# Attention, cross-attention, mixture of experts, recurrent mixing and gated FFN layers

A Trainium2 kernel in raw Bass, and a series of changes to it. Each change is traced through the code, then its result is given.

The kernel runs attention, cross-attention, a mixture of experts, a recurrent mixer, an FFN and a closing gate over 256 tokens of width 1024. The sync engine streams the weights as numbered units into a ring of `RING = 3` slots; for each unit the scalar engine makes a high part, the vector engine a low part, and the tensor engine multiplies with both. The semaphores `landed`, `hi_ready`, `lo_ready` and `unit_done` count these steps in unit order, and runtime loops over experts, heads and FFN steps compute their thresholds from the loop index. PSUM banks are passed between the tensor engine and the two readers by further semaphores. `fin_g` and `p_in` lie in memory that the recurrent buffers used, so the gpsimd engine loads them only when `x_rnn` has reached 2.

## The inputs

The reference program's inputs, by name, type and shape:

~~~text
x: float32 [1, 256, 1024]
mem: float32 [1, 256, 1024]
positions: int32 [1, 256]
attn_norm_g: float32 [1, 1024]
w_in: float32 [1, 1024, 2496]
mla_q_norm_g: float32 [1, 256]
mla_w_uq: float32 [1, 256, 768]
mla_kv_norm_g: float32 [1, 128]
mla_w_ukv: float32 [1, 128, 1024]
mla_q_qk_g: float32 [1, 192]
mla_k_qk_g: float32 [1, 192]
ret_gn_g: float32 [1, 512]
w_out: float32 [1, 1024, 1024]
cross_norm_g: float32 [1, 1024]
mem_norm_g: float32 [1, 1024]
cross_w_q: float32 [1, 1024, 1024]
cross_w_kv: float32 [1, 1024, 2048]
cross_q_qk_g: float32 [1, 256]
cross_k_qk_g: float32 [1, 256]
cross_w_o: float32 [1, 1024, 1024]
moe_norm_g: float32 [1, 1024]
router_w_group: float32 [1, 1024, 4]
router_b_group: float32 [1, 4]
router_w_expert: float32 [1, 1024, 32]
router_b_expert: float32 [1, 32]
expert_w_gate: float32 [1, 32, 1024, 256]
expert_w_up: float32 [1, 32, 1024, 256]
expert_w_down: float32 [1, 32, 256, 1024]
p_2: float32 [1, 1, 256, 256]
g_mix_2: float32 [1, 1024]
w_in_2: float32 [1, 1024, 7168]
conv4_w_2: float32 [1, 4, 1024]
conv4_b_2: float32 [1, 1024]
w_rg_r_2: float32 [1, 4, 256, 256]
b_rg_r_2: float32 [1, 4, 256]
w_rg_i_2: float32 [1, 4, 256, 256]
b_rg_i_2: float32 [1, 4, 256]
lru_lambda_2: float32 [1, 1024]
conv3_w_2: float32 [1, 3, 1024]
w_out_2: float32 [1, 1024, 1024]
g_ffn_2: float32 [1, 1024]
w_gate_up_2: float32 [1, 1024, 5632]
w_down_2: float32 [1, 2816, 1024]
g_ple_2: float32 [1, 1024]
w_ple_gate_2: float32 [1, 1024, 1024]
w_ple_2: float32 [1, 256, 1024]
g_final_2: float32 [1024]
~~~

## The kernel

This version passes the check below. Parts that the changes do not touch are left out, as marked.

~~~python
from contextlib import ExitStack
import numpy as np
import concourse.bass as bass
from concourse import mybir
F32 = mybir.dt.float32
F32R = mybir.dt.float32r
I32 = mybir.dt.int32
ALU = mybir.AluOpType
ACT = mybir.ActivationFunctionType
AX = mybir.AxisListType.X
P = 128
D = 1024
T = 2
KD = D // P
EPS = 1e-6
SLOT = 2048
RING = 3
HEADS = 4
NOPE, ROPE, QK = 128, 64, 192
CROSS = 256
GROUPS, PER_GROUP = 4, 8
EXPERTS = GROUPS * PER_GROUP
FF = 256
D_FF = 2816
STEPS_FFN = D_FF // FF
RET = 128
NEG = -1e30
VEC_ROWS = (4 + 3 + 4) * KD
def constants():
    ident = np.eye(P, dtype=np.float32)
    i = np.arange(P)
    mask = np.zeros((P, 2 * P), np.float32)
    mask[:, P:] = np.where(i[None, :] <= i[:, None], 0.0, NEG)
    j, q = np.arange(P)[:, None], np.arange(2 * P)[None, :]
    decay = []
    for h in range(HEADS):
# ... lines 37 to 43 left out
MAGIC = 1.5 * 2.0 ** 23
PI_BELOW = 3.1415925
HEAD_LINKS = 15
CONST_COLS = P + 2 * P + HEADS * 2 * P + 96 + PER_GROUP
def two_pi_parts():
    left, parts = 2 * np.pi, []
    for _ in range(3):
        unit = 2.0 ** (np.floor(np.log2(left)) - 7)
        parts.append(float(np.floor(left / unit) * unit))
        left -= parts[-1]
    return parts + [float(np.float32(left))]
def build(nc, a, out):
    with ExitStack() as ctx:
        program(nc, a, out, ctx)
def program(nc, a, out, ctx):
    def sb(name, shape, dt=F32):
        return ctx.enter_context(nc.sbuf_tensor(name, shape, dt))
    sems = {}
    def sem(name):
        if name not in sems:
            sems[name] = ctx.enter_context(nc.semaphore(name))
        return sems[name]
    bank = [ctx.enter_context(nc.psum_tensor(f"bank{b}", [P, 512], F32)) for b in range(8)]
# ... lines 67 to 84 left out
    MEM_G, ATTN_G, CROSS_G, MOE_G, MIX_G, FFN_G, PLE_G = range(7)
# ... lines 86 to 123 left out
    arena = attention_memory.enter_context(nc.sbuf_tensor("arena", [P, arena_words], F32))
    taken = [0]
    def part(words):
        at = taken[0]
        taken[0] += words
        assert taken[0] <= arena_words, taken[0]
        return arena[:, at:at + words]
# ... lines 131 to 159 left out
    def rb(name, shape, dt=F32):
        return recurrent_memory.enter_context(nc.sbuf_tensor(name, shape, dt))
    xpad = rb("xpad", [P, 2, 259])
    cpad = rb("cpad", [P, 2, 258])
    y_sq, y_in, y_tanh, c_in, q_inv, decay_a, u_in, states, gr_tanh, gc_tanh, merged = (
        rb(n, [P, 512]) for n in ("y_sq", "y_in", "y_tanh", "c_in", "q_inv", "decay_a", "u_in", "states", "gr_tanh",
                                  "gc_tanh", "merged"))
    rx, conv3, r_tanh, tau, i_tanh, root_tau = (
        rb(n, [P, 2, 256]) for n in ("rx", "conv3", "r_tanh", "tau", "i_tanh", "root_tau"))
    rx_hi, rx_lo = rb("rx_hi", [P, 512], F32R), rb("rx_lo", [P, 512], F32R)
    mT_hi, mT_lo = rb("mT_hi", [P, KD, 2 * P], F32R), rb("mT_lo", [P, KD, 2 * P], F32R)
    recurrent_memory.close()
    embed, ple_gate = sb("embed", [P, T, D]), sb("ple_gate", [P, T, D])
    fin_g = sb("fin_g", [P, D])
    p_in = sb("p_in", [P, T, 256])
    def columns(w, c0, n, h):
        return w.rearrange("(p k) n -> p k n", k=KD)[:, 4 * h:4 * h + 4, c0:c0 + n], 4 * n
# ... lines 177 to 180 left out
    U_LAT = len(before)
    before += [columns(w_in, 0, 448, h) for h in range(2)]
    U_RQ = len(before)
    for c in range(3):
        before += [columns(w_in, 448 + 512 * c, 512, h) for h in range(2)]
    U_RK, U_RV, U_UQ = U_RQ + 2, U_RQ + 4, U_RQ + 6
    before.append((a["mla_w_uq"][0].rearrange("(p k) n -> p (k n)", k=2), 1536))
    before.append((a["mla_w_ukv"][0], 1024))
    U_UKV, U_RG = U_UQ + 1, U_UQ + 2
    before += [columns(w_in, 448 + 512 * 3, 512, h) for h in range(2)]
    U_OUT = len(before)
    U_CQ, U_CO = U_OUT + 4, U_OUT + 8
# ... lines 193 to 195 left out
    U_MOE = len(before)
    U_HEADS = U_MOE + 3 * EXPERTS
    UNITS_HEAD = 9
    U_OUT2 = U_HEADS + UNITS_HEAD * HEADS
    U_FFN = U_OUT2 + 4
    U_PLE = U_FFN + 3 * STEPS_FFN
    U_END = U_PLE + 5
# ... lines 203 to 209 left out
    def cols_of(u):
        if u < U_MOE:
            return before[u][1]
        return 2048
    def count(u0, per=0, i=0):
        return i * per + u0 if per else u0
    def slot_uses(u0, per=0, i=0):
        return i * (16 * per // RING) + 16 * (u0 // RING + 1) if per else 16 * (u0 // RING + 1)
    landed = [sem(f"weights_landed{s}") for s in range(RING)]
    hi_ready, lo_ready, unit_done = sem("w_hi_ready"), sem("w_lo_ready"), sem("unit_done")
    def load_unit(sp, src, cols, u0, per=0, i=0):
        if u0 >= RING:
            sp.wait_ge(hi_ready, count(u0 - RING + 1, per, i))
            sp.wait_ge(lo_ready, count(u0 - RING + 1, per, i))
        s = u0 % RING
        dst = stage[:, s, 0:cols]
        if len(src.shape) == 3:
            dst = dst.rearrange("p (k n) -> p k n", k=src.shape[1])
        sp.dma_start(dst, src).then_inc(landed[s], 16)
    def split_hi(act, cols, u0, per=0, i=0):
        s = u0 % RING
        act.wait_ge(landed[s], slot_uses(u0, per, i))
        if u0 >= RING:
            act.wait_ge(unit_done, count(u0 - RING + 1, per, i))
        nc.scalar.activation(w_hi[:, s, 0:cols], stage[:, s, 0:cols], ACT.Copy).then_inc(hi_ready, 1)
    def split_lo(dve, cols, u0, per=0, i=0):
        s = u0 % RING
        dve.wait_ge(hi_ready, count(u0 + 1, per, i))
        nc.vector.tensor_tensor(w_lo[:, s, 0:cols], stage[:, s, 0:cols], w_hi[:, s, 0:cols].bitcast(F32),
                                ALU.subtract).then_inc(lo_ready, 1)
# ... lines 240 to 252 left out
    def to_fill(pe, name):
        b, g = where[name]
        if g:
            pe.wait_ge(freed[b - 4], g)
        return bank[b]
    def fills(ins, name):
        ins.then_inc(filled[where[name][0] - 4], 1)
    def product(eng, name):
        b, g = where[name]
        eng.wait_ge(filled[b - 4], g + 1)
        return bank[b]
    def frees(ins, name):
        ins.then_inc(freed[where[name][0] - 4], 1)
    def been_read(eng, name):
        b, g = where[name]
        eng.wait_ge(freed[b - 4], g + 1)
    def row(v):
        return v.rearrange("(o n) -> o n", o=1)
    small_loads = [(const[:], a["const"])]
    for n, g in enumerate(("mem_norm_g", "attn_norm_g", "cross_norm_g", "moe_norm_g", "g_mix_2", "g_ffn_2", "g_ple_2")):
        small_loads.append((norm_g[:, n], a[g][0].rearrange("(p k) -> p k", k=KD)))
    small_loads += [
# ... lines 275 to 281 left out
        (kvn_g[:], a["mla_kv_norm_g"][0].rearrange("(p k) -> p k", k=1)),
        (gn_g[:], a["ret_gn_g"].to_broadcast([P, 512])),
        (r_bias[:, 0:GROUPS], a["router_b_group"].to_broadcast([P, GROUPS])),
        (r_bias[:, GROUPS:], a["router_b_expert"].to_broadcast([P, EXPERTS])),
        (r_w[:, 0:KD * GROUPS], a["router_w_group"][0].rearrange("(p k) n -> p (k n)", k=KD)),
        (r_w[:, KD * GROUPS:], a["router_w_expert"][0].rearrange("(p k) n -> p (k n)", k=KD)),
    ]
    for n, g in enumerate(("mla_q_qk_g", "mla_k_qk_g")):
        small_loads.append((nope_g[:, n:n + 1], a[g][0, 0:NOPE].rearrange("(p k) -> p k", k=1)))
        small_loads.append((rope_g[:, n], a[g][:, NOPE:QK].to_broadcast([P, ROPE])))
    for n, g in enumerate(("cross_q_qk_g", "cross_k_qk_g")):
        for k in range(2):
# ... lines 294 to 299 left out
    def pair(c):
        return bank[2 * (c % 2):2 * (c % 2) + 2]
    signalled = [c for c in range(C_GATE + 2) if not (C_OUT <= c < C_CQ or C_CO <= c < C_PLE)]
    def chunk_read(eng, c):
        eng.wait_ge(chunk_freed[c % 2], sum(d % 2 == c % 2 for d in signalled if d <= c))
    def flat3(v):
        return v.rearrange("p k t -> p (k t)")
    def copy_half(eng, name, j, dst, scale):
        b = product(eng, name)
        return nc.scalar.activation(dst, b[:, 256 * j:256 * j + 256], ACT.Copy, scale=scale)
    def up_done(base, e):
        return base + 2 if isinstance(e, int) and e == 0 else e * 3 + (base + 1)
    def routing(dve, then):
        tt, ts, stt = nc.vector.tensor_tensor, nc.vector.tensor_scalar, nc.vector.scalar_tensor_tensor
        def scratch(n, width):
            return route[:, n, 0:T * width].rearrange("p (t e) -> p t e", t=T)
        def over(v, n):
            return v.to_broadcast([P, T, n])
        def largest(dst, src):
            then(nc.vector.tensor_reduce(dst.rearrange("p t o -> p (t o)"), src, AX, ALU.max))
        def total(dst, src):
            then(nc.vector.tensor_reduce(dst.rearrange("p t o -> p (t o)"), src, AX, ALU.add))
        def first_of_largest(dst, src, best, n):
            weight = first_weight[:, 0:n].unsqueeze(1).to_broadcast([P, T, n])
            largest(best, src)
            then(tt(dst, src, over(best, n), ALU.is_equal))
            then(tt(dst, dst, weight, ALU.mult))
            largest(best, dst)
            then(tt(dst, dst, over(best, n), ALU.is_equal))
        def pick(dst, src, wide):
            then(tt(wide, src, group_hot.unsqueeze(3).to_broadcast([P, T, GROUPS, PER_GROUP]), ALU.mult))
            then(nc.vector.tensor_reduce(dst, wide.rearrange("p t g e -> p t e g"), AX, ALU.add))
        been_read(dve, "router")
# ... lines 333 to 337 left out
        then(tt(diffs[:, :, 0:GROUPS], g_logit, over(best, GROUPS), ALU.subtract))
        then(tt(biased, g_logit, r_bias[:, 0:GROUPS].unsqueeze(1).to_broadcast([P, T, GROUPS]), ALU.add))
        first_of_largest(group_hot, biased, best, GROUPS)
        wide_ = route[:, 3].rearrange("p (t g e) -> p t g e", t=T, g=GROUPS)
        mine, bias = scratch(4, PER_GROUP), scratch(5, PER_GROUP)
        pick(mine, e_logit, wide_)
        pick(bias, r_bias[:, GROUPS:].rearrange("p (g e) -> p g e", g=GROUPS).unsqueeze(1).to_broadcast([P, T, GROUPS, PER_GROUP]), wide_)
        largest(best, mine)
        tt(diffs[:, :, GROUPS:], mine, over(best, PER_GROUP), ALU.subtract).then_inc(sem("route_diffs"), 1)
# ... lines 347 to 360 left out
        total(g_weight, ge)
        total(best, ee)
        then(nc.vector.reciprocal(best, best))
        then(tt(ee, ee, over(best, PER_GROUP), ALU.mult))
        then(tt(ee, ee, hot1, ALU.mult))
        total(best, ee)
        then(nc.vector.reciprocal(best, best))
        then(tt(ee, ee, over(best, PER_GROUP), ALU.mult))
        then(tt(ee, ee, over(g_weight, PER_GROUP), ALU.mult))
        then(ts(ee, ee, 0.5, None, ALU.mult))
        then(tt(gates[:].rearrange("p t (g e) -> p t g e", g=GROUPS), ee.unsqueeze(2).to_broadcast([P, T, GROUPS, PER_GROUP]),
                group_hot.unsqueeze(3).to_broadcast([P, T, GROUPS, PER_GROUP]), ALU.mult))
    block = ctx.enter_context(nc.Block())
    @block.sync
    def _(sp):
        sp.dma_start(xs[:], a["mem"][0].rearrange("(t p) d -> p t d", p=P)).then_inc(sem("mem_loaded"), 16)
        load_unit(sp, *before[0], 0)
        load_unit(sp, *before[1], 1)
        sp.dma_start(x[:], a["x"][0].rearrange("(t p) d -> p t d", p=P)).then_inc(sem("x_loaded"), 16)
        for u in range(2, U_MOE):
            load_unit(sp, *before[u], u)
        def swiglu_loads(gate_of, up_of, down_of, base, steps):
            load_unit(sp, gate_of(0), 2048, base)
            load_unit(sp, up_of(0), 2048, base + 1)
            with sp.Fori(0, steps - 1) as i:
                load_unit(sp, gate_of(i + 1), 2048, base + 2, 3, i)
                load_unit(sp, up_of(i + 1), 2048, base + 3, 3, i)
                load_unit(sp, down_of(i), 2048, base + 4, 3, i)
            load_unit(sp, down_of(steps - 1), 2048, base + 3 * steps - 1)
        def expert(w, k):
            rows = a[w][0].rearrange("e (p k) n -> e p (k n)", k=k)
            return lambda e: rows[bass.ds(e, 1)].rearrange("e p n -> p (e n)")
        swiglu_loads(expert("expert_w_gate", KD), expert("expert_w_up", KD), expert("expert_w_down", 2), U_MOE, EXPERTS)
        w_in2 = a["w_in_2"][0].rearrange("(p k) n -> p k n", k=KD)
        rg = [a[w][0].rearrange("h (k p) n -> h p k n", k=2) for w in ("w_rg_r_2", "w_rg_i_2")]
        with sp.Fori(0, HEADS) as h:
            for j, group in enumerate((0, 1, 3, 4, 2)):
                load_unit(sp, w_in2[:, :, bass.ds(h * 256 + group * D, 256)], 2048, U_HEADS + j, UNITS_HEAD, h)
            for j in range(2):
                src = rg[j][bass.ds(h, 1)].rearrange("h p k n -> p (h k) n")
                load_unit(sp, src, 512, U_HEADS + 5 + j, UNITS_HEAD, h)
            for j, group in enumerate((5, 6)):
                load_unit(sp, w_in2[:, :, bass.ds(h * 256 + group * D, 256)], 2048, U_HEADS + 7 + j, UNITS_HEAD, h)
        for n, unit in enumerate(middle):
            load_unit(sp, *unit, U_OUT2 + n)
        gu2 = a["w_gate_up_2"][0].rearrange("(p k) n -> p k n", k=KD)
        down2 = a["w_down_2"][0].rearrange("(c p k) n -> c p (k n)", k=2, p=P)
        swiglu_loads(lambda c: gu2[:, :, bass.ds(c * FF, FF)], lambda c: gu2[:, :, bass.ds(c * FF + D_FF, FF)],
                     lambda c: down2[bass.ds(c, 1)].rearrange("c p n -> p (c n)"), U_FFN, STEPS_FFN)
        for n, unit in enumerate(last):
            load_unit(sp, *unit, U_PLE + n)
        for t in range(T):
            sp.wait_ge(sem("result"), t + 1)
            sp.dma_start(out[0].rearrange("(t p) d -> p t d", p=P)[:, t], xs[:, t]).then_inc(sem("stored"), 16)
        sp.wait_ge(sem("stored"), 16 * T)
    @block.gpsimd
    def _(pool):
        nc.gpsimd.memset(half[:], 0.5).then_inc(sem("half_set"), 1)
        pool.wait_ge(sem("x_rnn"), 2)
        pool.dma_start(fin_g[:], row(a["g_final_2"]).to_broadcast([P, D])).then_inc(sem("last_loaded"), 16)
        pool.dma_start(p_in[:], a["p_2"][0, 0].rearrange("(t p) n -> p t n", p=P)).then_inc(sem("last_loaded"), 16)
    @block.scalar
    def _(act):
        for dst, src in small_loads:
            act.dma_start(dst, src).then_inc(sem("constants_loaded"), 16)
        chain = [0]
        def then(ins):
            chain[0] += 1
            ins.then_inc(sem("act_chain"), 1)
            act.wait_ge(sem("act_chain"), chain[0])
        split = [0]
        def splits_to(u):
            while split[0] < u:
                split_hi(act, cols_of(split[0]), split[0])
                split[0] += 1
        def square_sums(src, junk, name):
            for t in range(T):
                nc.scalar.activation(junk[:, t], src[:, t], ACT.Square, accum_out=sums[:, t:t + 1]).then_inc(sem(name + "_sums"), 1)
        def root(dst, src, inverse_ready, n=1):
            act.wait_ge(sem(inverse_ready), n)
            return nc.scalar.activation(dst, src, ACT.Sqrt)
        def scaled(src, name):
            then(root(rstd[:], inverse[:], name + "_inverse"))
            for t in range(T):
                nc.scalar.activation(xs[:, t], src[:, t], ACT.Copy, scale=rstd[:, t:t + 1]).then_inc(sem(name + "_scaled"), 1)
        def high_parts(name, gain):
            for n in range(4):
                b = product(act, f"{name}{n}")
                if gain is None:
                    ins = nc.scalar.activation(xT_hi[:, 2 * n:2 * n + 2].rearrange("p k t -> p (k t)"), b[:, :], ACT.Copy)
                else:
                    for j in range(2):
                        k = 2 * n + j
                        ins = nc.scalar.activation(xT_hi[:, k], b[:, 256 * j:256 * j + 256], ACT.Copy, scale=norm_g[:, gain, k:k + 1])
                ins.then_inc(sem(name + "_hi"), 1)
        def norm(src, ready, name, gain):
            for s, n in ready:
                act.wait_ge(sem(s), n)
            square_sums(src, xs, name)
            scaled(src, name)
            high_parts(name, gain)
        def head_squares(src_of, n, width, name):
            for m in range(n):
                ins = nc.scalar.activation(flat3(hidden[:])[:, 0:width], src_of(m), ACT.Square, accum_out=head_sums[:, m:m + 1])
                if m < n - 1:
                    then(ins)
            ins.then_inc(sem(name + "_sums"), 1)
        def copy_to(dst, name, rows=P, **kw):
            b = product(act, name)
            n = int(np.prod(dst.shape[1:]))
            src = b[0:rows, 0:n]
            if len(dst.shape) == 3:
                src = src.rearrange("p (k n) -> p k n", k=dst.shape[1])
            return nc.scalar.activation(dst, src, ACT.Copy, **kw)
# ... lines 475 to 527 left out
        root(lat_rstd[:], lat_inv[:], "lat_inverse").then_inc(sem("lat_rstd"), 1)
        def wide_copy(c, u, dst, name=None):
            act.wait_ge(unit_done, u + 1)
            for t in range(T):
                ins = nc.scalar.activation(dst[:, t], pair(c)[t][:, :], ACT.Copy)
            ins.then_inc(chunk_freed[c % 2], 1)
# ... lines 534 to 584 left out
        for n in range(3):
            frees(copy_to(probsT[:, 512 * n:512 * n + 512], f"pT{n}"), f"pT{n}")
        high_parts("cat", None)
        splits_to(U_CQ + 2)
        norm(x, [("x_attn", 2)], "crossq", CROSS_G)
# ... lines 590 to 609 left out
        for n in range(4):
            frees(copy_to(c_probsT[:, n // 2, 2 * (n % 2):2 * (n % 2) + 2], f"cp{n}"), f"cp{n}")
        high_parts("catc", None)
        splits_to(U_MOE + 2)
        norm(x, [("x_cross", 2)], "moe", MOE_G)
# ... lines 615 to 619 left out
            def tanhs(e):
                act.wait_ge(unit_done, up_done(base, e))
                for t in range(T):
                    nc.scalar.activation(silu_t[:, t], bank[4 + t][:, 0:FF], ACT.Tanh, scale=0.5).then_inc(sem(name + "_tanh"), 1)
            def high(e):
                act.wait_ge(sem(name + "_turned"), e + 1)
                nc.scalar.activation(aT_hi[:].rearrange("p k t -> p (k t)"), bank[6][:, :], ACT.Copy).then_inc(sem(name + "_aT_hi"), 1)
            def step(i, first=False):
                if not first:
                    split_hi(act, SLOT, base + 1, 3, i)
                split_hi(act, SLOT, base + 2, 3, i)
                tanhs(i)
                split_hi(act, SLOT, base + 3, 3, i)
                high(i)
# ... lines 634 to 644 left out
        with act.Fori(0, HEADS) as h:
            def unit(j):
                split_hi(act, 512 if j in (5, 6) else SLOT, U_HEADS + j, UNITS_HEAD, h)
            def done(j):
                act.wait_ge(unit_done, h * UNITS_HEAD + (U_HEADS + j + 1))
            def blocks(b):
                return b[:, :].rearrange("p (f t) -> p f t", f=2)
# ... lines 652 to 656 left out
            nc.scalar.activation(y_sq[:], bank[1][:, :], ACT.Square)
            nc.scalar.activation(y_in[:], bank[1][:, :], ACT.Copy).then_inc(sem("y_copied"), 1)
            act.wait_ge(sem("conv4_done"), h + 1)
            nc.scalar.activation(rx_hi[:], rx[:].rearrange("p f t -> p (f t)"), ACT.Copy).then_inc(sem("rx_hi"), 1)
            unit(4)
            done(2)
            nc.scalar.activation(c_in[:], bank[2][:, :], ACT.Copy).then_inc(sem("c_copied"), 1)
            act.wait_ge(sem("gelu_inner"), h + 1)
            nc.scalar.activation(y_tanh[:], y_sq[:], ACT.Tanh, scale=float(np.sqrt(2 / np.pi))).then_inc(sem("gelu_tanh"), 1)
# ... lines 666 to 669 left out
            for f in range(2):
                nc.scalar.activation(r_tanh[:, f], blocks(bank[7])[:, f], ACT.Tanh, scale=0.5,
                                     bias=half_br[:, bass.ds(h * 2 + f, 1)]).then_inc(sem("r_tanh"), 1)
            act.wait_ge(sem("r_tanh"), h * 2 + 2)
            for f in range(2):
                nc.scalar.activation(tau[:, f], r_tanh[:, f], ACT.Tanh, scale=softplus2[:, bass.ds(h * 2 + f, 1)],
                                     bias=softplus2[:, bass.ds(h * 2 + f, 1)]).then_inc(sem("tau"), 1)
            unit(8)
            done(6)
            for f in range(2):
                nc.scalar.activation(i_tanh[:, f], blocks(bank[0])[:, f], ACT.Tanh, scale=0.5,
                                     bias=half_bi[:, bass.ds(h * 2 + f, 1)]).then_inc(sem("i_tanh"), 1)
            act.wait_ge(sem("tau"), h * 2 + 2)
            nc.scalar.activation(root_tau[:], tau[:], ACT.Sqrt).then_inc(sem("root_tau"), 1)
            split_hi(act, SLOT, U_HEADS + 9, UNITS_HEAD, h)
            split_hi(act, SLOT, U_HEADS + 10, UNITS_HEAD, h)
            done(7)
            nc.scalar.activation(gr_tanh[:], bank[5][:, :], ACT.Tanh, scale=0.5).then_inc(sem("gr_tanh"), 1)
            done(8)
            nc.scalar.activation(gc_tanh[:], bank[6][:, :], ACT.Tanh, scale=0.5).then_inc(sem("gc_tanh"), 1)
            act.wait_ge(sem("merged"), h + 1)
            nc.scalar.activation(flat3(mT_hi[:])[:, bass.ds(h * 512, 512)], merged[:], ACT.Copy, scale=0.5).then_inc(sem("mT_hi"), 1)
        split[0] = U_OUT2 + 2
        splits_to(U_FFN + 2)
        norm(x, [("x_rnn", 2)], "ffn", FFN_G)
        swiglu("ffn", U_FFN, STEPS_FFN)
        split[0] = U_PLE
# ... lines 697 to 714 left out
    def _(dve):
        chain = [0]
        def then(ins):
            chain[0] += 1
            ins.then_inc(sem("dve_chain"), 1)
            dve.wait_ge(sem("dve_chain"), chain[0])
        split = [0]
        def splits_to(u):
            while split[0] < u:
                split_lo(dve, cols_of(split[0]), split[0])
                split[0] += 1
        tt, ts, stt = nc.vector.tensor_tensor, nc.vector.tensor_scalar, nc.vector.scalar_tensor_tensor
        def inverse_of(dst, src, width, ready, n, signal):
            dve.wait_ge(sem(ready), n)
            then(ts(dst, src, 1.0 / width, EPS, ALU.mult, ALU.add))
            nc.vector.reciprocal(dst, dst).then_inc(sem(signal), 1)
        def low_half(name, j, lo, hi, gain):
            b = bank[where[name][0]]
            return stt(lo, b[:, 256 * j:256 * j + 256], gain, hi.bitcast(F32), ALU.mult, ALU.subtract)
        def low_parts(name, gain):
            for n in range(4):
                dve.wait_ge(sem(name + "_hi"), n + 1)
                b = bank[where[f"{name}{n}"][0]]
                if gain is None:
                    ins = tt(flat3(xT_lo[:, 2 * n:2 * n + 2]), b[:, :], flat3(xT_hi[:, 2 * n:2 * n + 2]).bitcast(F32), ALU.subtract)
                else:
# ... lines 741 to 744 left out
        def norm(name, gain):
            inverse_of(inverse[:], sums[:], D, name + "_sums", T, name + "_inverse")
            low_parts(name, gain)
        def rope(src, dst, lo, hi, ta, tb):
            n = hi - lo
            cos, sin = (trig[:, w, :, lo:hi].unsqueeze(2).to_broadcast([P, T, HEADS, n]) for w in (0, 1))
            x1, x2 = src[:, :, :, 0:n], src[:, :, :, n:2 * n]
            tt(dst[:, :, :, 0:n], x1, cos, ALU.mult)
# ... lines 753 to 757 left out
        def heads4(v, d):
            return v.rearrange("p (t h d) -> p t h d", t=T, d=d)
# ... lines 760 to 764 left out
        for t in range(T):
            ins = ts(angle[:, 0, 96 * t:96 * t + 96], inv_freq, pos_f[:, t:t + 1], None, ALU.mult)
        then(ins)
        then(ts(angle[:, 3], angle[:, 0], float(np.float32(1 / (2 * np.pi))), MAGIC, ALU.mult, ALU.add))
        then(ts(angle[:, 3], angle[:, 3], MAGIC, None, ALU.subtract))
        for piece in two_pi_parts():
            then(stt(angle[:, 0], angle[:, 3], -piece, angle[:, 0], ALU.mult, ALU.add))
# ... lines 772 to 776 left out
        y, z, w, s = (lam_t[:, n] for n in (1, 2, 3, 4))
        then(ts(z, y, 2.0, None, ALU.add))
        then(nc.vector.reciprocal(z, z))
        then(tt(z, z, y, ALU.mult))
        then(tt(w, z, z, ALU.mult))
        then(ts(s, w, 1.0 / 19, None, ALU.mult))
        for n in range(8, 0, -1):
            then(stt(s, s, 1.0 / (2 * n + 1), w, ALU.add, ALU.mult))
        then(stt(s, s, 1.0, z, ALU.add, ALU.mult))
        then(ts(softplus2[:], lam, -1.0, 0.0, ALU.mult, ALU.max))
        then(stt(softplus2[:], s, 2.0, softplus2[:], ALU.mult, ALU.add))
        then(ts(softplus2[:], softplus2[:], 2.0, None, ALU.mult))
        ts(half_br, half_br, 0.5, None, ALU.mult)
        then(ts(half_bi, half_bi, 0.5, None, ALU.mult))
        dve.wait_ge(sem("router_hi"), 1)
        tt(r_lo[:], r_w[:], r_hi[:].bitcast(F32), ALU.subtract).then_inc(sem("router_lo"), 1)
# ... lines 793 to 795 left out
        for m in range(8):
            part_ = k_cross[:, m // 4, 256 * (m % 4):256 * (m % 4) + 256]
            ins = ts(part_, part_, head_rstd[:, m:m + 1], None, ALU.mult)
        ins.then_inc(sem("kc_scaled"), 1)
        splits_to(U_LAT + 2)
# ... lines 801 to 807 left out
        for t in range(T):
            ts(latent[:, t, 0:256], latent[:, t, 0:256], lat_rstd[:, t:t + 1], None, ALU.mult)
            ins = ts(latent[:, t, 256:384], latent[:, t, 256:384], lat_rstd[:, 2 + t:3 + t], None, ALU.mult)
        ins.then_inc(sem("lat_scaled"), 1)
# ... lines 812 to 888 left out
        then(nc.vector.tensor_reduce(top[:, 4:8], scores[:, 512:1536].rearrange("p (h k) -> p h k", h=4), AX, ALU.max))
        ts(neg_top[:, 0:8], top[:, 0:8], -(QK ** -0.5), None, ALU.mult).then_inc(sem("masked"), 1)
        dve.wait_ge(sem("exped"), 8)
        then(nc.vector.reciprocal(exp_inv[:, 0:8], exp_sum[:, 0:8]))
# ... lines 893 to 899 left out
        def add_chunks(chunk, u, signal):
            for c in range(2):
                dve.wait_ge(unit_done, u + 2 * c + 2)
                for t in range(T):
                    dst = x[:, t, 512 * c:512 * c + 512]
                    ins = tt(dst, dst, pair(chunk + c)[t][:, :], ALU.add)
                ins.then_inc(sem(signal), 1)
# ... lines 907 to 915 left out
        for n in range(4):
            b = product(dve, f"cs{n}")
            then(nc.vector.tensor_reduce(top[:, 2 * n:2 * n + 2], b[:, :].rearrange("p (h k) -> p h k", h=2), AX, ALU.max))
            ts(neg_top[:, 2 * n:2 * n + 2], top[:, 2 * n:2 * n + 2], -(CROSS ** -0.5), None, ALU.mult).then_inc(sem("cross_top"), 1)
        for n in range(4):
            been_read(dve, f"cs{n}")
# ... lines 922 to 935 left out
            def hiddens(e):
                for t in range(T):
                    dve.wait_ge(sem(name + "_tanh"), e * 2 + (t + 1))
                    stt(silu_g[:, t], silu_t[:, t], 1.0, bank[4 + t][:, 0:FF], ALU.add, ALU.mult).then_inc(sem(name + "_silu"), 1)
                for t in range(T):
                    dve.wait_ge(sem(name + "_silu"), e * 2 + (t + 1))
                    stt(hidden[:, t], bank[4 + t][:, FF:2 * FF], gate_of(t, e), silu_g[:, t], ALU.mult, ALU.mult)\
                        .then_inc(sem(name + "_hidden"), 1)
            def low(e):
                dve.wait_ge(sem(name + "_aT_hi"), e + 1)
                tt(flat3(aT_lo[:]), bank[6][:, :], flat3(aT_hi[:]).bitcast(F32), ALU.subtract).then_inc(sem(name + "_aT_lo"), 1)
            def step(i, first=False):
                if not first:
                    split_lo(dve, SLOT, base + 1, 3, i)
                split_lo(dve, SLOT, base + 2, 3, i)
                hiddens(i)
                split_lo(dve, SLOT, base + 3, 3, i)
                low(i)
# ... lines 954 to 960 left out
        def add_down(last_unit, signal):
            dve.wait_ge(unit_done, last_unit + 1)
            for n in range(4):
                dst = x[:, n % 2, 512 * (n // 2):512 * (n // 2) + 512]
                tt(dst, dst, bank[n][:, :], ALU.add).then_inc(sem(signal), 1)
# ... lines 966 to 973 left out
        with dve.Fori(0, HEADS) as h:
            links = [0]
            def link(ins):
                links[0] += 1
                ins.then_inc(sem("head_chain"), 1)
                dve.wait_ge(sem("head_chain"), h * HEAD_LINKS + links[0])
            def unit(j):
                split_lo(dve, 512 if j in (5, 6) else SLOT, U_HEADS + j, UNITS_HEAD, h)
            def done(j):
                dve.wait_ge(unit_done, h * UNITS_HEAD + (U_HEADS + j + 1))
            def col(v, tap, f):
                return v[:, bass.ds(h * 2 + (tap * KD + f), 1)]
# ... lines 986 to 994 left out
            unit(3)
            dve.wait_ge(sem("y_copied"), h + 1)
            link(ts(y_sq[:], y_sq[:], 0.044715, 1.0, ALU.mult, ALU.add))
            tt(y_sq[:], y_sq[:], y_in[:], ALU.mult).then_inc(sem("gelu_inner"), 1)
# ... lines 999 to 1003 left out
            link(stt(y_in[:], y_tanh[:], 1.0, y_in[:], ALU.add, ALU.mult))
            dve.wait_ge(sem("c_copied"), h + 1)
            done(3)
            tt(cpad[:, :, 2:258], bank[3][:, :].rearrange("p (f t) -> p f t", f=2),
               c_in[:].rearrange("p (f t) -> p f t", f=2), ALU.mult).then_inc(sem("cx_read"), 1)
            dve.wait_ge(sem("cx_read"), h + 1)
            for f in range(2):
                ins = ts(conv3[:, f], cpad[:, f, 0:256], col(conv3_w, 0, f), None, ALU.mult)
            for tap in range(1, 3):
                link(ins)
# ... lines 1014 to 1023 left out
            tf = tau[:].rearrange("p f t -> p (f t)")
            link(ts(q_inv[:], tf, 1.0, None, ALU.add))
            link(nc.vector.reciprocal(q_inv[:], q_inv[:]))
            ts(decay_a[:], q_inv[:], 2.0, -1.0, ALU.mult, ALU.add)
            dve.wait_ge(sem("i_tanh"), h * 2 + 2)
            stt(u_in[:], i_tanh[:].rearrange("p f t -> p (f t)"), 1.0, rx[:].rearrange("p f t -> p (f t)"), ALU.add, ALU.mult)
            dve.wait_ge(sem("root_tau"), h + 1)
            link(tt(q_inv[:], root_tau[:].rearrange("p f t -> p (f t)"), q_inv[:], ALU.mult))
# ... lines 1032 to 1038 left out
            split_lo(dve, SLOT, U_HEADS + 10, UNITS_HEAD, h)
            dve.wait_ge(sem("gr_tanh"), h + 1)
            stt(y_in[:], gr_tanh[:], 1.0, y_in[:], ALU.add, ALU.mult)
            dve.wait_ge(sem("gc_tanh"), h + 1)
            link(stt(y_conv, gc_tanh[:], 1.0, y_conv, ALU.add, ALU.mult))
            stt(merged[:], y_in[:], 0.5, y_conv, ALU.mult, ALU.add).then_inc(sem("merged"), 1)
            dve.wait_ge(sem("mT_hi"), h + 1)
# ... lines 1046 to 1049 left out
        splits_to(U_FFN + 2)
        add_chunks(C_OUT2, U_OUT2, "x_rnn")
        norm("ffn", FFN_G)
        dve.wait_ge(sem("half_set"), 1)
# ... lines 1054 to 1068 left out
        dve.wait_ge(sem("final_rstd"), 1)
        dve.wait_ge(sem("last_loaded"), 32)
        for t in range(T):
            stt(xs[:, t], x[:, t], rstd[:, t:t + 1], fin_g[:], ALU.mult, ALU.mult).then_inc(sem("result"), 1)
    @block.tensor
    def _(pe):
        mm = nc.tensor.matmul
        def three(o, k_hi, k_lo, v_hi, v_lo, start, stop):
            mm(o, k_hi, v_hi, start=start, stop=False)
            mm(o, k_hi, v_lo, start=False, stop=False)
            return mm(o, k_lo, v_hi, start=False, stop=stop)
        def transpose(o, src):
            return nc.tensor.transpose(o, src, ident)
        def chunk_free(c):
            if c >= 2:
                chunk_read(pe, c - 2)
        def wide_unit(u, c, h, cols, th, tl):
            s = u % RING
            pe.wait_ge(lo_ready, u + 1)
            for k in range(4):
                for t in range(T):
                    kk, at = 4 * h + k, cols * k
                    ins = three(pair(c)[t][:, 0:cols], th[:, kk, P * t:P * t + P], tl[:, kk, P * t:P * t + P],
                                w_hi[:, s, at:at + cols], w_lo[:, s, at:at + cols], start=kk == 0, stop=kk == KD - 1)
            ins.then_inc(unit_done, 1)
        def wide(c, u, cols=512, xt=None, th=xT_hi, tl=xT_lo, free=True):
            if free:
                chunk_free(c)
            for h in range(2):
                if xt is not None:
                    for n in (2 * h, 2 * h + 1):
                        been_read(pe, f"{xt}{n}")
                wide_unit(u + h, c, h, cols, th, tl)
# ... lines 1102 to 1111 left out
        def turn_tiles(name, src_of, n=2):
            for i in range(n):
                b = to_fill(pe, f"{name}{i}")
                for j in range(2):
                    for t in range(T):
                        src = src_of(2 * i + j, t)
                        ins = transpose(b[0:src.shape[1], 256 * j + P * t:256 * j + P * t + P], src)
                fills(ins, f"{name}{i}")
# ... lines 1120 to 1199 left out
        def score(o, h, q, keys):
            mm(o, qT_n[:, h, q], kT_n[:, h, keys], start=True, stop=False)
            return mm(o, qT_r[0:ROPE, h, q], kT_r[0:ROPE, h, keys], start=False, stop=True)
# ... lines 1203 to 1287 left out
            def columns_of(which, u0, per, i):
                pe.wait_ge(lo_ready, count(u0 + 1, per, i))
                s = u0 % RING
                for k in range(KD):
                    for t in range(T):
                        ins = three(bank[4 + t][:, FF * which:FF * which + FF], xT_hi[:, k, P * t:P * t + P], xT_lo[:, k, P * t:P * t + P],
                                    w_hi[:, s, FF * k:FF * k + FF], w_lo[:, s, FF * k:FF * k + FF], start=k == 0, stop=k == KD - 1)
                ins.then_inc(unit_done, 1)
            def down(e, u0, per, i, first=False, last_step=False):
                pe.wait_ge(lo_ready, count(u0 + 1, per, i))
                pe.wait_ge(sem(name + "_aT_lo"), e + 1)
                s = u0 % RING
                for k in range(2):
                    for t in range(T):
                        for c in range(2):
                            at = D * k + 512 * c
                            ins = three(bank[2 * c + t][:, :], aT_hi[:, k, P * t:P * t + P], aT_lo[:, k, P * t:P * t + P],
                                        w_hi[:, s, at:at + 512], w_lo[:, s, at:at + 512],
                                        start=first and k == 0, stop=last_step and k == 1)
                ins.then_inc(unit_done, 1)
            def turn_hidden(e):
                pe.wait_ge(sem(name + "_hidden"), e * 2 + 2)
                view = hidden[:].rearrange("p t (q k) -> p t k q", k=2)
                for k in range(2):
                    for t in range(T):
                        ins = transpose(bank[6][:, 256 * k + P * t:256 * k + P * t + P], view[:, t, k])
                ins.then_inc(sem(name + "_turned"), 1)
            columns_of(0, base, 0, 0)
            columns_of(1, base + 1, 0, 0)
            turn_hidden(0)
            def step(i, first=False):
                pe.wait_ge(sem(name + "_hidden"), i * 2)
                columns_of(0, base - 1, 3, i)
                columns_of(1, base, 3, i)
                down(i - 1, base + 1, 3, i, first=first)
                turn_hidden(i)
            step(1, first=True)
            with pe.Fori(2, steps) as i:
                step(i)
            down(steps - 1, base + 3 * steps - 1, 0, 0, last_step=True)
        swiglu("moe", U_MOE, EXPERTS)
        turn_xs("mix", [("mix_scaled", T)])
        for n in range(4):
            been_read(pe, f"mix{n}")
        pe.wait_ge(sem("x_moe"), 4)
        with pe.Fori(0, HEADS) as h:
            def features(j, b):
                pe.wait_ge(lo_ready, h * UNITS_HEAD + (U_HEADS + j + 1))
                s = (U_HEADS + j) % RING
                for f in range(2):
                    for k in range(KD):
                        at = 256 * k + P * f
                        o = bank[b][:, 256 * f:256 * f + 256]
                        mm(o, w_hi[:, s, at:at + P], xT_hi[:, k, :], start=k == 0, stop=False)
                        mm(o, w_hi[:, s, at:at + P], xT_lo[:, k, :], start=False, stop=False)
                        ins = mm(o, w_lo[:, s, at:at + P], xT_hi[:, k, :], start=False, stop=k == KD - 1)
                ins.then_inc(unit_done, 1)
            def block_diagonal(j, b):
                pe.wait_ge(lo_ready, h * UNITS_HEAD + (U_HEADS + j + 1))
                s = (U_HEADS + j) % RING
                for f in range(2):
                    for k in range(2):
                        at = 256 * k + P * f
                        o = bank[b][:, 256 * f:256 * f + 256]
                        mm(o, w_hi[:, s, at:at + P], rx_hi[:, 256 * k:256 * k + 256], start=k == 0, stop=False)
                        mm(o, w_hi[:, s, at:at + P], rx_lo[:, 256 * k:256 * k + 256], start=False, stop=False)
                        ins = mm(o, w_lo[:, s, at:at + P], rx_hi[:, 256 * k:256 * k + 256], start=False, stop=k == 1)
                ins.then_inc(unit_done, 1)
            for j in range(5):
                features(j, j)
            pe.wait_ge(sem("rx_lo"), h + 1)
            block_diagonal(5, 7)
            pe.wait_ge(sem("rx_copied"), h + 1)
            block_diagonal(6, 0)
            features(7, 5)
            features(8, 6)
        pe.wait_ge(sem("mT_lo"), HEADS)
        for c in range(2):
            wide(C_OUT2 + c, U_OUT2 + 2 * c, th=mT_hi, tl=mT_lo, free=False)
        turn_xs("ffn", [("ffn_scaled", T)])
        for n in range(4):
            been_read(pe, f"ffn{n}")
        pe.wait_ge(sem("x_rnn"), 2)
        swiglu("ffn", U_FFN, STEPS_FFN)
        pe.wait_ge(sem("last_loaded"), 32)
        b = to_fill(pe, "pT")
        view = p_in[:].rearrange("p t (q k) -> p t k q", k=2)
        for k in range(2):
            for t in range(T):
                ins = transpose(b[:, 256 * k + P * t:256 * k + P * t + P], view[:, t, k])
        fills(ins, "pT")
        been_read(pe, "pT")
        pe.wait_ge(sem("x_ffn"), 4)
        pe.wait_ge(lo_ready, U_PLE + 1)
        s = U_PLE % RING
        for c in range(2):
            for k in range(2):
                for t in range(T):
                    at = D * k + 512 * c
                    ins = three(pair(C_PLE + c)[t][:, :], aT_hi[:, k, P * t:P * t + P], aT_lo[:, k, P * t:P * t + P],
                                w_hi[:, s, at:at + 512], w_lo[:, s, at:at + 512], start=k == 0, stop=k == 1)
        ins.then_inc(unit_done, 1)
        turn_xs("ple", [("ple_scaled", T)])
        for c in range(2):
            chunk_read(pe, C_PLE + c)
        for c in range(2):
            wide(C_GATE + c, U_PLE + 1 + 2 * c, xt="ple", free=False)
_INS = ("x mem positions attn_norm_g w_in mla_q_norm_g mla_w_uq mla_kv_norm_g mla_w_ukv mla_q_qk_g mla_k_qk_g "
        "ret_gn_g w_out cross_norm_g mem_norm_g cross_w_q cross_w_kv cross_q_qk_g cross_k_qk_g cross_w_o moe_norm_g "
        "router_w_group router_b_group router_w_expert router_b_expert expert_w_gate expert_w_up expert_w_down p_2 "
        "g_mix_2 w_in_2 conv4_w_2 conv4_b_2 w_rg_r_2 b_rg_r_2 w_rg_i_2 b_rg_i_2 lru_lambda_2 conv3_w_2 w_out_2 "
        "g_ffn_2 w_gate_up_2 w_down_2 g_ple_2 w_ple_gate_2 w_ple_2 g_final_2").split()
def kernel(**inputs):
    import numpy as _np
    import concourse.bacc as _bacc
    from concourse import mybir as _mybir
    from concourse.bass_utils import run_bass_kernel_spmd as _run
    nc = _bacc.Bacc("TRN2", target_bir_lowering=False, num_devices=1)
    arrays, aps = {}, {}
    for name in _INS:
        arrays[f"in_{name}_dram"] = _np.ascontiguousarray(inputs[name])
    arrays["in_const_dram"] = constants()
    for name in _INS + ["const"]:
        v = arrays[f"in_{name}_dram"]
        aps[name] = nc.dram_tensor(f"in_{name}_dram", v.shape, _mybir.dt.from_np(v.dtype), kind="ExternalInput").ap()
    result = nc.dram_tensor("out_0_dram", (1, T * P, D), _mybir.dt.float32, kind="ExternalOutput").ap()
# ... lines 1414 to 1417 left out
~~~

## The check

Each version is built for the chip and then run in the instruction-level simulator with its race detector on. The run must end, and the outputs must be finite and agree with the reference within bounds. A version can fail by a data race (a PSUM bank conflict among them), a semaphore race, a deadlock, NaN or inf, wrong values, a read of memory that it has not written, or a refusal by the build. The simulator fills memory that was never written with NaN and refuses most reads of bytes that still belong to an earlier tile.

## Change 1, to the kernel above

This one passes the check and is taken as given; a later change starts from it.

~~~diff
--- before.py
+++ after.py
@@ -1331,7 +1331,9 @@
             been_read(pe, f"mix{n}")
         pe.wait_ge(sem("x_moe"), 4)
         with pe.Fori(0, HEADS) as h:
-            def features(j, b):
+            def features(j, b, ready=None):
+                for s_, v in ready or []:
+                    pe.wait_ge(sem(s_), v)
                 pe.wait_ge(lo_ready, h * UNITS_HEAD + (U_HEADS + j + 1))
                 s = (U_HEADS + j) % RING
                 for f in range(2):
@@ -1353,9 +1355,13 @@
                         mm(o, w_hi[:, s, at:at + P], rx_lo[:, 256 * k:256 * k + 256], start=False, stop=False)
                         ins = mm(o, w_lo[:, s, at:at + P], rx_hi[:, 256 * k:256 * k + 256], start=False, stop=k == 1)
                 ins.then_inc(unit_done, 1)
-            for j in range(5):
-                features(j, j)
+            features(0, 0, [("i_tanh", h * 2)])
+            features(1, 1, [("y_copied", h)])
+            features(2, 2, [("c_copied", h)])
+            features(3, 3, [("cx_read", h)])
+            features(4, 4, [("b_read", h)])
             pe.wait_ge(sem("rx_lo"), h + 1)
+            pe.wait_ge(sem("r_tanh"), h * 2)
             block_diagonal(5, 7)
             pe.wait_ge(sem("rx_copied"), h + 1)
             block_diagonal(6, 0)
~~~

## Change 2, to the kernel above

~~~diff
--- before.py
+++ after.py
@@ -1331,7 +1331,9 @@
             been_read(pe, f"mix{n}")
         pe.wait_ge(sem("x_moe"), 4)
         with pe.Fori(0, HEADS) as h:
-            def features(j, b):
+            def features(j, b, ready=None):
+                for s_, v in ready or []:
+                    pe.wait_ge(sem(s_), v)
                 pe.wait_ge(lo_ready, h * UNITS_HEAD + (U_HEADS + j + 1))
                 s = (U_HEADS + j) % RING
                 for f in range(2):
@@ -1359,8 +1361,8 @@
             block_diagonal(5, 7)
             pe.wait_ge(sem("rx_copied"), h + 1)
             block_diagonal(6, 0)
-            features(7, 5)
-            features(8, 6)
+            features(7, 5, [("gr_tanh", h)])
+            features(8, 6, [("gc_tanh", h)])
         pe.wait_ge(sem("mT_lo"), HEADS)
         for c in range(2):
             wide(C_OUT2 + c, U_OUT2 + 2 * c, th=mT_hi, tl=mT_lo, free=False)
~~~

`features` gains an optional list of waits, and the calls that fill banks 5 and 6 use it to wait for `gr_tanh` and `gc_tanh` to reach `h`. Two things are to be checked: whether earlier heads alone bring both semaphores to `h`, and whether the refills of banks 0 to 4 and 7, which get no new wait, are ordered after the previous head's reads.

`gr_tanh` and `gc_tanh` rise once per head, on the scalar activations that read `bank[5]` and `bank[6]`; heads 0 to h - 1 give `h`. When the tensor engine arrives it has passed `block_diagonal(6, 0)`, which needs `lo_ready` at `h * UNITS_HEAD + (U_HEADS + 7)`. In head h - 1 the scalar engine's last split is `U_HEADS + 10`, unit 1 of head h, so units 2 to 6 are split behind its wait on `merged`. The vector engine signals `merged` after waiting for both semaphores, so the new waits are already met.

Banks 3, 4 and 7 take units 3, 4 and 5: `unit(3)` stands in the vector engine's pass of head h, behind its earlier reads, and the scalar engine's reads precede `merged`. Bank 2 takes unit 2, split behind `merged`, which follows the wait on `c_copied`. Bank 1 takes split `U_HEADS + 10`; its `split_lo` follows the wait on `y_copied`. Bank 0 takes split `U_HEADS + 9`, behind both `i_tanh` activations in a scalar queue that the Trainium skill's page "PSUM — Partial Sum Buffer" calls strict FIFO.

Verdict: it passes the check.

Result: the version passed the check.

## Change 3, on top of change 1

~~~diff
--- before.py
+++ after.py
@@ -1365,8 +1365,8 @@
             block_diagonal(5, 7)
             pe.wait_ge(sem("rx_copied"), h + 1)
             block_diagonal(6, 0)
-            features(7, 5)
-            features(8, 6)
+            features(7, 5, [("gr_tanh", h)])
+            features(8, 6, [("gc_tanh", h)])
         pe.wait_ge(sem("mT_lo"), HEADS)
         for c in range(2):
             wide(C_OUT2 + c, U_OUT2 + 2 * c, th=mT_hi, tl=mT_lo, free=False)
~~~

The calls of `features` that fill banks 5 and 6 now wait for `gr_tanh` and `gc_tanh` to reach `h`. Two things are to be checked: whether those semaphores are signalled by the last reads of banks 5 and 6 in each head, and whether `h` increments of each can arrive without work that the tensor engine issues after the wait.

The scalar activation into `gr_tanh[:]` reads `bank[5][:, :]`, the whole bank, and carries the increment of `gr_tanh`; the one into `gc_tanh[:]` does the same for bank 6. Each stands once in the head's body, and the vector engine then works on the SBUF results. The Trainium skill's page "PSUM — Partial Sum Buffer" states that an increment attached to an engine instruction fires on its completion. A count of `h` therefore means that heads 0 to h - 1 have finished reading, and at head 0 the threshold is 0.

In head h - 1 these activations wait for `done(7)` and `done(8)`, products that the tensor engine issued in that head. The splits ahead of them, `U_HEADS + 9` and `U_HEADS + 10`, need `unit_done` only up to units 6 and 7 of head h - 1.

Before the new waits the tensor engine also passes `block_diagonal(6, 0)`, whose `lo_ready` count includes units that the scalar engine splits after waiting for head h - 1's `merged`. `merged` follows the vector engine's waits on both semaphores. Both counts stand at `h` on arrival, so no circle forms.

Verdict: it passes the check.

Result: the version passed the check.

## Change 4, on top of change 3

~~~diff
--- before.py
+++ after.py
@@ -403,6 +403,9 @@
                 load_unit(sp, w_in2[:, :, bass.ds(h * 256 + group * D, 256)], 2048, U_HEADS + 7 + j, UNITS_HEAD, h)
         for n, unit in enumerate(middle):
             load_unit(sp, *unit, U_OUT2 + n)
+        sp.wait_ge(sem("x_rnn"), 2)
+        sp.dma_start(fin_g[:], row(a["g_final_2"]).to_broadcast([P, D])).then_inc(sem("last_loaded"), 16)
+        sp.dma_start(p_in[:], a["p_2"][0, 0].rearrange("(t p) n -> p t n", p=P)).then_inc(sem("last_loaded"), 16)
         gu2 = a["w_gate_up_2"][0].rearrange("(p k) n -> p k n", k=KD)
         down2 = a["w_down_2"][0].rearrange("(c p k) n -> c p (k n)", k=2, p=P)
         swiglu_loads(lambda c: gu2[:, :, bass.ds(c * FF, FF)], lambda c: gu2[:, :, bass.ds(c * FF + D_FF, FF)],
@@ -416,9 +419,6 @@
     @block.gpsimd
     def _(pool):
         nc.gpsimd.memset(half[:], 0.5).then_inc(sem("half_set"), 1)
-        pool.wait_ge(sem("x_rnn"), 2)
-        pool.dma_start(fin_g[:], row(a["g_final_2"]).to_broadcast([P, D])).then_inc(sem("last_loaded"), 16)
-        pool.dma_start(p_in[:], a["p_2"][0, 0].rearrange("(t p) n -> p t n", p=P)).then_inc(sem("last_loaded"), 16)
     @block.scalar
     def _(act):
         for dst, src in small_loads:
~~~

The loads of `fin_g` and `p_in` move from gpsimd to sync, where they and their wait on `x_rnn` stand before the `U_FFN` unit loads. Two things are to be checked: whether `last_loaded` at 32 still means that both buffers have landed, and whether the vector engine can reach the `add_chunks` that signals `x_rnn` using only units loaded before that wait.

With the gpsimd loads gone, the two sync loads are the ones that add to `last_loaded`, 16 each. A count of 32 needs the full increment of both, so `pe.wait_ge(sem("last_loaded"), 32)` before the transposes of `p_in` and `dve.wait_ge(sem("last_loaded"), 32)` before the final `stt` each cover both buffers. The count holds.

The wait on `x_rnn` is another matter. On the vector engine `add_chunks(C_OUT2, U_OUT2, "x_rnn")` needs products of units up to `U_OUT2 + 3` only, all loaded ahead of sync's wait. But it is queued behind `splits_to(U_FFN + 2)`, which takes in units `U_FFN` and `U_FFN + 1`, and the queue runs in order.

`split_lo` of `U_FFN` waits for `hi_ready` at `U_FFN + 1`. `split_hi` of `U_FFN` on the scalar engine waits for the `landed` semaphore of slot `U_FFN % RING` to gain the 16 of that unit's load. Sync issues that load, the first of `swiglu_loads` with base `U_FFN`, only after `sp.wait_ge(sem("x_rnn"), 2)`. `x_rnn` stays at 0, and sync, scalar and vector wait on one another for good.

Verdict: it deadlocks.

Result: the version deadlocked.

~~~text
DeadlockException: Deadlock detected!
simulate(): machine quiescent with 17 timeline(s) still parked — deadlock:
  core 0 I-1063: parked on SemWait { wait: SyncWait { sync_type: semaphore, id: 100, ant_name: Some("weights_landed0"), wait_mode: sem_ge_imm, wait_value: Some(912), wait_reg: None }, receive_overhead_ns: 4 }
  core 0 I-2067: parked on SemWait { wait: SyncWait { sync_type: semaphore, id: 103, ant_name: Some("w_hi_ready"), wait_mode: sem_ge_imm, wait_value: Some(169), wait_reg: None }, receive_overhead_ns: 7 }
  core 0 I-2069: parked on DeviceAcquire { device: Engine { engine: DVE, component: WAIT_STAGE }, role: OTHER, parts: DeviceParts { mask: 65535, mode: 0 } }
  core 0 I-2071: parked on DeviceAcquire { device: Engine { engine: DVE, component: WAIT_STAGE }, role: OTHER, parts: DeviceParts { mask: 65535, mode: 0 } }
[cut]
~~~
